# A change to a kernel

A Trainium2 kernel in Tile. Each change is traced through the code before it is run; then its result is given, and at the end why.

## The inputs

From the reference program:

~~~python
D_MODEL = 1024
BATCH = 1
SEQ = 1024
DEPTH = 1
CHUNK = 64
BAND_CHUNKS = 9
ATTN_HEADS = 8
HEAD_DIM = 64
ATTN_WIDTH = ATTN_HEADS * HEAD_DIM
POOL_WINDOWS = (2, 4, 8, 16)
POOL_GROUPS = len(POOL_WINDOWS)
POOL_WIDTH = D_MODEL // 2
POOL_GROUP_DIM = POOL_WIDTH // POOL_GROUPS
MAX_REL_DIST = 256
N_REL = 2 * MAX_REL_DIST + 1
D_FF = 2816
CONV_WIDTH = 3
N_BRANCH = 2
IN_WIDTH = 3 * ATTN_WIDTH + POOL_WIDTH + N_BRANCH * D_MODEL
EPS = 1e-6
kernel_name = "hybrid_chunk_attn_pool_sandwich"
_drawn_inputs = setup_inputs
def setup_inputs(seed: int = 0) -> dict:
    key = jax.random.key(seed)
    ks = jax.random.split(key, 20)
    f32 = jnp.float32
    def nrm(k, shape, s):
        return jax.random.normal(k, shape, f32) * s
    return {
        "x": jax.random.normal(ks[0], (BATCH, SEQ, D_MODEL), f32),
        "norm_mix_pre": 1.0 + nrm(ks[1], (DEPTH, D_MODEL), 0.05),
        "w_in": nrm(ks[2], (DEPTH, D_MODEL, IN_WIDTH), D_MODEL ** -0.5),
        "b_gate": nrm(ks[3], (DEPTH, N_BRANCH * D_MODEL), 0.01),
        "rel_bias": nrm(ks[4], (DEPTH, ATTN_HEADS, N_REL), 0.1),
        "w_attn_out": nrm(ks[5], (DEPTH, ATTN_WIDTH, D_MODEL), ATTN_WIDTH ** -0.5),
        "w_pool_group": nrm(ks[6], (DEPTH, POOL_GROUPS, POOL_GROUP_DIM, POOL_GROUP_DIM), POOL_GROUP_DIM ** -0.5),
        "pool_scale": 1.0 + nrm(ks[7], (DEPTH, POOL_WIDTH), 0.1),
        "w_pool_out": nrm(ks[8], (DEPTH, POOL_WIDTH, D_MODEL), POOL_WIDTH ** -0.5),
        "w_o": nrm(ks[9], (DEPTH, D_MODEL, D_MODEL), D_MODEL ** -0.5),
        "norm_mix_post": 1.0 + nrm(ks[10], (DEPTH, D_MODEL), 0.05),
        "norm_ffn_pre": 1.0 + nrm(ks[11], (DEPTH, D_MODEL), 0.05),
        "w_up": nrm(ks[12], (DEPTH, D_MODEL, 2 * D_FF), D_MODEL ** -0.5),
        "conv_w": nrm(ks[13], (DEPTH, CONV_WIDTH, 2 * D_FF), CONV_WIDTH ** -0.5),
        "conv_b": nrm(ks[14], (DEPTH, 2 * D_FF), 0.01),
        "w_down": nrm(ks[15], (DEPTH, D_FF, D_MODEL), D_FF ** -0.5),
        "norm_ffn_post": 1.0 + nrm(ks[16], (DEPTH, D_MODEL), 0.05),
    }
def setup_inputs(seed=0):
    import zlib
    import numpy as np
    out = dict(_drawn_inputs(seed))
    spreads = {}
    factors = {'b_gate': 8.0, 'rel_bias': 6.42, 'conv_b': 7.049}
    for name, (base, spread) in spreads.items():
        noise = np.random.default_rng([zlib.crc32(name.encode()), seed]).standard_normal(out[name].shape)
        drawn = base * np.exp(spread * noise) if base else spread * noise
        out[name] = __import__('jax').numpy.asarray(drawn.astype(out[name].dtype))
    for name, factor in factors.items():
        out[name] = (out[name] * factor).astype(out[name].dtype)
    return out
~~~

## The kernel

This version passes the check below. Parts that the changes do not touch are left out, as marked.

~~~python
from contextlib import ExitStack
import numpy as np
import concourse.bass as bass
import concourse.tile as tile
from concourse import mybir
from concourse._compat import with_exitstack
from concourse.masks import make_identity
F32 = mybir.dt.float32
F32R = mybir.dt.float32r
AF = mybir.ActivationFunctionType
ALU = mybir.AluOpType
PSUM = bass.MemoryType.PSUM
DRAM = bass.MemoryType.DRAM
P = 128
S = 1024
D = 1024
H = 8
DH = 64
# ... lines 19 to 21 left out
EPS = 1e-6
C_BGATE = 0
C_PSCALE = 16
C_CB = 20
C_CW = 64
C_INV = 196
C_GAIN = 212
NCOL = 220
IN_PAIRS = (
    [(16 + m, 24 + m) for m in range(4)]
    + [(12, 13), (14, 15)]
    + [(8, 9), (10, 11)]
    + [(16 + m, 24 + m) for m in range(4, 8)]
# ... lines 35 to 41 stand in the diff
        if kw.get("space") is not DRAM:
            kw["reuse_waits"] = "tile"
        return st.enter_context(tc.tile_pool(name=name, bufs=bufs, **kw))
    const = pool(ctx, "const", 1)
    rawp = pool(ctx, "rawp", 6)
    wsp = pool(ctx, "wsp", 4)
    dram = ctx.enter_context(tc.tile_pool(name="dram", bufs=1, space=DRAM))
    q_d = dram.tile([4, 2, P, S], F32, name="q_d")
    k_d = dram.tile([4, 2, P, S], F32, name="k_d")
    v_d = dram.tile([4, 2, P, 1024], F32, name="v_d")
    u_d = dram.tile([4, P, S], F32, name="u_d")
    sig_d = dram.tile([16, P, S], F32, name="sig_d")
    tb_d = dram.tile([8, P, S], F32, name="tb_d")
    x1_d = dram.tile([8, P, D], F32, name="x1_d")
    g_d = dram.tile([NG, P, S], F32, name="g_d")
    cv = const.tile([P, NCOL], F32, name="cv")
    ident = const.tile([P, P], F32, name="ident")
    def raw_tile(name):
        return rawp.tile([P, 2048], F32, tag="raw", name=name)
    def split(hi, lo, src, eng=None):
        A.copy(hi, src)
        (eng or V).tensor_tensor(lo, src, hi.bitcast(F32), ALU.subtract)
    def mm3(ps, wh, wl, xh, xl, start, stop):
        n = len(wh)
        for i in range(n):
            for p, (a, b) in enumerate(((wh, xh), (wh, xl), (wl, xh))):
                nc.tensor.matmul(
                    ps, a[i], b[i],
                    start=start and i == 0 and p == 0,
                    stop=stop and i == n - 1 and p == 2,
                    skip_group_check=True,
                )
    def split_w(src, name, eng=None, place=None):
        if place is not None:
            wt = place()
            wh, wl = wt[:, 0], wt[:, 1]
        else:
            wh = wsp.tile([P, 4, P], F32R, tag="wh", name=f"wh_{name}")
            wl = wsp.tile([P, 4, P], F32R, tag="wl", name=f"wl_{name}")
        split(wh, wl, src, eng)
        return wh, wl
    def half_product(raw, X, psp, name, t, tag, evict, ns=1, ws=None, place=None, eng=None):
        w = raw.rearrange("p (f q k c) -> p f q k c", f=2, q=2, k=4)
        acc = [psp.tile([P, 512], F32, tag=tag, name=f"{name}_{f}{t}") for f in range(2)]
        ws = {} if ws is None else ws
        for n in range(ns):
            c = slice(n * 512 // ns, (n + 1) * 512 // ns)
            for i in range(2):
                for f in range(2):
                    if (f, i) not in ws:
                        ws[f, i] = split_w(w[:, f, i], f"{name}_{t}{i}{f}", eng, place)
                    wh, wl = ws[f, i]
                    th, tl = X[i, t]
                    mm3(acc[f][:, c], [wh[:, k] for k in range(4)], [wl[:, k] for k in range(4)],
                        [th[:, k, c] for k in range(4)], [tl[:, k, c] for k in range(4)], i == 0, i == 1)
        for f in range(2):
            evict(f, t, acc[f], None)
    def operands(tp, q, X=None):
        X = X or {}
        T = {f"B{i + 1}{j + 1}": x for (i, j), x in X.items()}
        def sp(name, src, tag=None, cols=False):
            tag = tag or name
            hi = tp.tile([P, 4, 512], F32R, tag=f"{tag}h", name=f"{name}h")
            lo = tp.tile([P, 4, 512], F32R, tag=f"{tag}l", name=f"{name}l")
            for c in range(2):
                s = (slice(None), slice(None), slice(256 * c, 256 * c + 256)) if cols else (
                    slice(None), slice(2 * c, 2 * c + 2))
                split(hi[s], lo[s], src[s], G if name in () else None)
            T[name] = (hi, lo)
            return hi, lo
        def sub(o, a, b, eng):
            for c in range(2):
                s = slice(2 * c, 2 * c + 2)
                eng.tensor_tensor(o[:, s], a[:, s], b[:, s], ALU.subtract)
# ... lines 116 to 129 left out
    class Pair:
        def __init__(self, raw, T, psp, tmp, name, evict, np_=6, eng=G):
            self.early, self.eng = False, eng
# ... lines 133 to 139 left out
        def st(self, n):
            return self.tmp.tile([P, 4, P], F32, tag="S", name=f"{n}_{self.name}", bufs=4)
        def pt(self, n):
            return self.tmp.tile([P, 512], F32, tag="pp", name=f"{n}_{self.name}", bufs=self.np_)
        def bank(self, n):
            return self.psp.tile([P, 512], F32, tag=n, name=f"{n}_{self.name}")
        def prod(self, ps, wsrc, tn, start, n):
            wh, wl = split_w(wsrc, f"{n}_{self.name}")
            th, tl = self.T[tn]
            mm3(ps, [wh[:, i] for i in range(4)], [wl[:, i] for i in range(4)],
                [th[:, i] for i in range(4)], [tl[:, i] for i in range(4)], start, True)
        def first(self):
# ... lines 152 to 171 left out
        def p12(self, w, c1):
            self.early, self.c1 = True, c1
            w = w.rearrange("p (q k c) -> p q k c", q=2, k=4)
            Z = self.bank("m")
            self.prod(Z, w[:, 0], "B11", True, "1")
            A.copy(c1, Z)
            Z = self.bank("m")
            self.prod(Z, w[:, 1], "B21", True, "2")
            self.evict(0, 0, Z, c1)
        def p2(self):
            Z = self.bank("Z")
            self.prod(Z, self.w12, "B21", True, "2")
            self.evict(0, 0, Z, self.c1)
        def p6(self):
            self.u2 = self.pt("u2")
            if self.early:
                self.X = self.bank("X")
# ... lines 189 to 191 left out
            else:
                A.copy(self.u2, self.X)
        def p3(self):
            self.prod(self.Y, self.s4, "B22", False, "3")
            self.evict(0, 1, self.Y, self.u2)
        def p7(self, last):
            self.prod(self.X, self.s3, "T3", False, "7")
            if last:
                self.c7 = self.pt("p7")
                A.copy(self.c7, self.X)
            self.evict(1, 1, self.X, self.c5)
        def p4(self, last):
            X, c = (self.bank("Z"), self.c7) if last else (self.X, self.c1 if self.early else None)
            self.prod(X, self.w22, "T4", last, "4")
            self.evict(1, 0, X, c)
    def run_pair(pair, after, hooks=(), begun=False):
# ... lines 208 to 215 left out
        if after is not None:
            after.first()
# ... lines 218 to 228 left out
    def rstd_of(r, ssq, tmp, n, off=eps):
        v = tmp.tile([P, n], F32, tag="rs_v", name="rs_v")
        s = tmp.tile([P, n], F32, tag="rs_s", name="rs_s")
        a = tmp.tile([P, n], F32, tag="rs_a", name="rs_a")
        V.tensor_scalar(v, ssq, 1.0 / D, off, ALU.mult, ALU.add)
        A.activation(s, ssq, AF.Sqrt, scale=1.0 / D, bias=off)
        V.reciprocal(r, s)
        if n == 1:
            V.scalar_tensor_tensor(a, r, r, v, ALU.mult, ALU.mult)
        else:
            V.tensor_tensor(a, r, r, ALU.mult)
            V.tensor_tensor(a, a, v, ALU.mult)
        V.tensor_scalar(a, a, -0.5, 1.5, ALU.mult, ALU.add)
        V.tensor_tensor(r, r, a, ALU.mult)
    def transpose_to(q, src, t, ps_tile, ev="AA"):
        js = slice((t % 4) * P, (t % 4) * P + P)
        for i in range(2):
            ps = ps_tile()
            for b in range(4):
                c = (4 * i + b) * P
                nc.tensor.transpose(ps[:, b * P:(b + 1) * P], src[:, c:c + P], ident)
            (A.copy if ev[i] == "A" else V.tensor_copy)(
                q[i, t // 4][:, :, js], ps.rearrange("p (k n) -> p k n", k=4))
    mx = [[], []]
    with ExitStack() as ph:
        Tp = pool(ph, "Tp1", 1)
        tmp = pool(ph, "tmp1", 2)
        psp = pool(ph, "ps1", 2, space=PSUM)
        raws = {}
        def load_win(pi):
            raws[pi] = raw_tile(f"win{pi}")
            nc.sync.dma_start(raws[pi], w_in[pi])
        def half_tile(name):
            return tmp.tile([P, 512], F32, tag="pp", bufs=6, name=name)
        def out_tile(f, dt=F32):
            return tmp.tile([P, 512], dt, tag="hl", bufs=4, name=f)
        def two(tag, name):
            return [Tp.tile([P, 4, 512], F32R, tag=tag + x, name=name + x) for x in "hl"]
        XR = {(0, 0): two("T1", "XR00")}
        xts = []
        for n, tag in enumerate(("B11h", "B11l", "B21h", "B21l")):
            x2 = Tp.tile([P, 2, D], F32, tag=tag, name=f"x{n}")
            xts += [x2[:, 0], x2[:, 1]]
        XR[1, 0] = two("T2", "XR10")
        sq = Tp.tile([P, D], F32, tag="B22h", name="sq")
# ... lines 274 to 293 stand in the diff
            nc.sync.dma_start(xts[n], xn[n])
        warm = const.tile([P, 1], F32, name="warm")
        G.memset(warm, 1.0)
        A.activation(warm, warm, AF.Sqrt)
# ... lines 298 to 341 stand in the diff
                V.scalar_tensor_tensor(x, x, gain(i, k), Rb[j], ALU.mult, ALU.mult)
        def evict_first(pi, t):
# ... lines 344 to 350 stand in the diff
        T = {}
        def operand(name, src):
            hi, lo = T[name] = two(name, name)
            for c in range(2):
                s = slice(2 * c, 2 * c + 2)
                split(hi[:, s], lo[:, s], src[:, s])
        def sub(o, a, b):
# ... lines 358 to 372 stand in the diff
                s = slice(512 * t, 512 * t + 512)
                if 8 <= b < 12:
                    if b not in vds:
                        vds[b] = tmp.tile([P, S], F32, tag="o", bufs=4, name=f"vd{b}")
                    d = vds[b][:, s]
                else:
                    d = half_tile(f"d{b}_{t}")
                if add is not None:
                    V.tensor_tensor(d, ps, add, ALU.add)
                elif b < 16:
# ... lines 383 to 391 stand in the diff
                    nc.sync.dma_start(u_d[b - 12][:, s], d)
                else:
                    c = C_BGATE + b - 16
                    A.activation(d, ps if add is None else d, AF.Sigmoid, bias=cv[:, c:c + 1])
                    A.dma_start(sig_d[b - 16][:, s], d)
            return evict
        def values(b):
            for t in range(2):
                pv = psp.tile([P, 512], F32, tag="m", name="vps")
                for i in range(4):
                    c = 512 * t + i * P
                    nc.tensor.transpose(pv[:, i * P:(i + 1) * P], vds[b][:, c:c + P], ident)
                pv = pv.rearrange("p (k h d) -> p k h d", k=4, h=2)
                vt = tmp.tile([P, 4, 2, 2, DH], F32R, tag="o", bufs=4, name="vt")
                split(vt[:, :, :, 0, :], vt[:, :, :, 1, :], pv)
                nc.sync.dma_start(v_d[b - 8, t], vt.bitcast(F32).rearrange("p k h a d -> p (k h a d)"))
        def pooled_load(m):
            u = tmp.tile([P, S], F32, tag="o", name=f"u{m}", bufs=4)
            nc.sync.dma_start(u, u_d[m])
            return u
        def pooled_path(m, u):
            w = POOL_WINDOWS[m]
            src = u
            step = 1
            while step < w:
                dst = tmp.tile([P, S], F32, tag="o", bufs=4, name=f"pl{m}_{step}")
                V.tensor_copy(dst[:, :step], src[:, :step])
                V.tensor_tensor(dst[:, step:], src[:, step:], src[:, :S - step], ALU.add)
                src = dst
                step *= 2
            e = w - 1
            V.tensor_tensor(src[:, :e], src[:, :e], cv[:, C_INV:C_INV + e], ALU.mult)
            V.tensor_tensor(src[:, :e], src[:, :e], u[:, :e], ALU.subtract)
            V.scalar_tensor_tensor(src[:, e:], src[:, e:], 1.0 / w, u[:, e:], ALU.mult, ALU.subtract)
            hi = tmp.tile([P, S], F32R, tag="o", bufs=4, name=f"pdh{m}")
            lo = tmp.tile([P, S], F32R, tag="o", bufs=4, name=f"pdl{m}")
            split(hi, lo, src)
            return hi, lo
        def pooled_out(m, hi, lo):
            wg = tmp.tile([P, P], F32, tag="S", bufs=4, name=f"wg{m}")
            nc.sync.dma_start(wg, w_pg[m])
            wgh = out_tile(f"wgh{m}", F32R)[:, :P]
            wgl = out_tile(f"wgl{m}", F32R)[:, :P]
            split(wgh, wgl, wg)
            for j in range(2):
                s = slice(512 * j, 512 * j + 512)
                ps = psp.tile([P, 512], F32, tag="m", name=f"mxp{m}")
                mm3(ps, [wgh], [wgl], [hi[:, s]], [lo[:, s]], True, True)
                mo = half_tile(f"mo{m}")
                A.activation(mo, ps, AF.Identity, scale=cv[:, C_PSCALE + m:C_PSCALE + m + 1])
                split(*(mx[x][m // 2][:, m % 2, s] for x in range(2)), mo)
        def pair_in(n, eng=G):
            p = Pair(raws.get(n), T, psp, tmp, f"i{n}", evict_in(IN_PAIRS[n]), 6, eng or G)
            return p
        vds, pd = {}, None
        for pi, fb in enumerate(IN_PAIRS):
            for n in (pi + 1, pi + 2):
                if n < len(IN_PAIRS) and n not in raws and pi >= 1 and (pi < 8 or n == pi + 1):
                    load_win(n)
            if pi in (9, 11):
                for x in range(2):
# ... lines 453 to 491 stand in the diff
                for n in (4, 5):
                    w = tmp.tile([P, 1024], F32, tag="o", bufs=4, name=f"w12_{n}")
                    nc.sync.dma_start(w, w_in[n][:, :1024])
                    c = out_tile(f"c1_{n}")
                    wh.append((w, c))
                operand("B11", q[0, 0])
# ... lines 498 to 503 stand in the diff
                nxt.p2()
                operand("T1", q[0, 0])
                early = []
                for n in range(2):
                    p = pair_in(4 + n, None)
                    p.p12(*wh[n])
                    early.append(p)
                    if n == 0:
                        pair.first()
                        sub(q[0, 0], q[1, 1], q[0, 0])
                        operand("T2", q[0, 0])
                pair.sums()
# ... lines 516 to 518 left out
            elif pi == 2:
                nxt.first()
                pair.p6()
                operand("T3", q[0, 1])
                pair.p3()
                sub(q[1, 0], q[1, 0], q[0, 0])
                nxt.sums()
                pair.p7(False)
                operand("T4", q[1, 0])
                nxt.p5()
                pair.p4(False)
                pair = nxt
            else:
                after = early[pi - 3] if 3 <= pi < 5 else pair_in(pi + 1) if pi + 1 < len(IN_PAIRS) else None
                if after is not None and after.early:
# ... lines 534 to 539 stand in the diff
            if pd is not None:
                pooled_out(pi - 9, *pd)
            pd = pooled_path(pi - 8, u) if u is not None else None
    atp = ExitStack()
    ap_ = pool(atp, "atp", 1, side="right")
    ath = ap_.tile([P, 4, S], F32R, name="ath")
    atl = ap_.tile([P, 4, S], F32R, name="atl")
    wrp = pool(atp, "wrp", 2, side="right")
    def load_block(wsrc, m, name):
        wr = wrp.tile([P, 4, P], F32, tag="wr", name=f"wr_{name}{m}")
        nc.sync.dma_start(wr, wsrc[m])
        return wr
    def out_block(wr, m, xh, xl, ps_tile, name, eng=None):
        wh, wl = split_w(wr, f"{name}{m}", eng)
        r = []
        for j in range(2):
            s = slice(512 * j, 512 * j + 512)
            ps = ps_tile(s)
            mm3(ps, [wh[:, i] for i in range(4)], [wl[:, i] for i in range(4)],
                [xh[:, i, s] for i in range(4)], [xl[:, i, s] for i in range(4)], True, True)
            r.append((s, ps))
        return r
    yas = {}
    def load_ya(m):
        st = wrp.tile([P, 2, S], F32, tag="ya", name=f"ya{m}", bufs=3)
        nc.sync.dma_start(st[:, 0], sig_d[m])
        nc.sync.dma_start(st[:, 1], tb_d[m])
# ... lines 567 to 576 stand in the diff
                              v_d[m].rearrange("t p n -> p t n"))
            vvs[m] = vv
        def load_head(h):
# ... lines 580 to 587 stand in the diff
                o = slice(64 * i, 64 * i + 64)
                nc.sync.dma_start(qs[o].bitcast(F32), q_d[m, i][r])
                nc.sync.dma_start(kh[o].bitcast(F32), k_d[m, 0][r])
                nc.sync.dma_start(kl[o].bitcast(F32), k_d[m, 1][r])
            bt = atn.tile([P, 640], F32, tag="bt", name=f"bt{h}")
            nc.sync.dma_start(bt, bias[h])
            e = G if h else V
            e.memset(bt[0:64, 576:640], -1e30)
# ... lines 596 to 603 stand in the diff
            qs, kh, kl, bt = heads[h]
            pes = []
            for a in range(2):
                j = 2 * J + a
                n = min(P * (j + 1), 640)
                k0 = max(0, P * j - 512)
                pst = psS.tile([P, 1024], F32, tag="s", name="pst")
                if n == 640:
                    for c in range(2):
                        for x, kk in enumerate((kh, kl)):
                            nc.tensor.matmul(
                                pst[:, 512 * c:512 * c + 320], qs[:, j * P:(j + 1) * P],
                                kk[:, k0 + 320 * c:k0 + 320 * c + 320],
# ... lines 617 to 619 left out
                else:
                    nn = max(n, 256)
                    for x, kk in enumerate((kh, kl)):
                        nc.tensor.matmul(pst[:, :nn], qs[:, j * P:(j + 1) * P], kk[:, :nn],
# ... lines 624 to 626 left out
                sm = atn.tile([P, 640], F32, tag="sm", name="sm", bufs=3)
                so = sm.rearrange("p (c n) -> p c n", c=2) if n == 640 else sm[:, :n]
                st = atn.tile([P, 4], F32, tag="st", name="st", bufs=6)
                V.tensor_tensor_reduce(so, sv, bv, -1.0, 3e38, ALU.add, ALU.min, st[:, 0:1])
                pe = atn.tile([P, 640], F32, tag="pe", name="pe", bufs=6)
                A.activation(pe[:, :n], sm[:, :n], AF.Exp, scale=-1.0, bias=st[:, 0:1],
                             accum_out=st[:, 1:2])
                V.reciprocal(st[:, 2:3], st[:, 1:2])
                G.tensor_scalar(pe[:, :n], pe[:, :n], st[:, 2:3], 1.0, ALU.mult, ALU.mult)
                pes.append((pe, n // P))
            return pes
        def transposed(J, pes):
# ... lines 639 to 648 left out
            for runs in banks:
                tp = psT.tile([P, 512], F32, tag="t", name="tp")
                c = 0
                for pe, b0, n, s0, a in runs:
                    for b in range(b0, b0 + n):
                        nc.tensor.transpose(tp[:, c * P:(c + 1) * P], pe[:, b * P:(b + 1) * P], ident)
# ... lines 655 to 662 left out
                for c, n, (hi, lo) in moves:
                    split(hi, lo, tp[:, c * P:(c + n) * P].rearrange("p (b q) -> p b q", b=n))
        avs = {}
        def values_of(h, J):
            m, e = h // 2, h % 2
            vv = vvs[m]
# ... lines 669 to 673 left out
            for s in slots:
                kb = 2 * J - 4 + s
                for x, t in enumerate(PT[J % 2]):
# ... lines 677 to 681 left out
            r = slice(64 * e, 64 * e + 64)
            o = slice(64 - 64 * e, 128 - 64 * e)
            sm2 = atn.tile([P, 512], F32, tag="sm2", name="sm2")
            A.copy(sm2[r], f[o])
            V.tensor_tensor(sm2[r], f[r], sm2[r], ALU.add)
            qsl = slice(256 * J - 256, 256 * J + 256)
            split(ath[r, m, qsl], atl[r, m, qsl], sm2[r], G)
        def yb_units():
            for m in range(8):
                sg, wr = ybs[m]
                wh, wl = split_w(wr, f"yb{m}", G if m else V)
                for j in range(2):
                    s = slice(512 * j, 512 * j + 512)
                    ps = psf.tile([P, 512], F32, tag="yb", name="ybp")
                    for i in (0, 2):
                        mm3(ps, [wh[:, k] for k in (i, i + 1)], [wl[:, k] for k in (i, i + 1)],
# ... lines 698 to 700 left out
                        if i == 2:
                            V.tensor_tensor(sg[:, s], ps, sg[:, s], ALU.mult)
                            if j:
                                nc.sync.dma_start(tb_d[m], sg)
                                if m < 6:
                                    load_yb(m + 2)
                        yield
        load_head(0)
        load_yb(0)
        load_pair(0)
        load_head(1)
        load_yb(1)
        PT = []
        for i in range(2):
            pth = atn.tile([P, 6, 256], F32R, name=f"pth{i}", bufs=1)
            ptl = atn.tile([P, 6, 256], F32R, name=f"ptl{i}", bufs=1)
            for t in (pth, ptl):
                G.memset(t[:, 0, 128:256].bitcast(F32), 0.0)
# ... lines 719 to 725 stand in the diff
            if i < len(steps):
                h, J = steps[i]
                if J == 0 and 0 < h < 7:
                    load_head(h + 1)
                    if h % 2:
                        load_pair(h // 2 + 1)
                pend[i] = scores(h, J)
            if 1 <= i <= len(steps):
                transposed(steps[i - 1][1], pend.pop(i - 1))
            for _ in range(NU[i]):
                next(units, None)
            if i >= 2:
                values_of(*steps[i - 2])
        load_ya(0)
        load_ya(1)
        for _ in units:
# ... lines 742 to 746 left out
    mix = [[[(mp if j else home).tile([P, 4, 512], F32R, tag=f"m{i + 1}{x}", name=f"mix{j}{i}{x}")
             for i in range(2)] for x in "hl"] for j in range(2)]
    wopa = pool(mixp, "wopa", 4)
    wo = []
    def load_wo(k2):
        raw = raw_tile(f"wo{k2}")
        nc.sync.dma_start(raw.rearrange("p (k n) -> p k n", k=2),
                          w_o[2 * k2:2 * k2 + 2].rearrange("k p n -> p k n"))
        return raw
    def split_wo(raw, wop, eng=None):
        for k in range(2):
            hi = wop.tile([P, D], F32R, tag="woh", name="woh")
            lo = wop.tile([P, D], F32R, tag="wol", name="wol")
            split(hi, lo, raw[:, k * D:(k + 1) * D], eng)
            wo.append((hi, lo))
    with ExitStack() as ph:
        psy = pool(ph, "psy", 2, space=PSUM)
        wraw = []
        for m in range(8):
# ... lines 766 to 769 left out
            sg, tb, wr = yas[m]
            y = psy.tile([P, S], F32, tag="y", name="y")
            out_block(wr, m, ath, atl, lambda s: y[:, s], "ya", G)
            for s in (slice(0, S),) if m < 7 else (slice(0, 512), slice(512, S)):
                V.tensor_tensor(sg[:, s], y[:, s], sg[:, s], ALU.mult)
                V.tensor_tensor(tb[:, s], sg[:, s], tb[:, s], ALU.add)
# ... lines 776 to 786 left out
    def load_wup(g):
        raws[g] = raw_tile(f"wup{g}")
        nc.sync.dma_start(raws[g], w_up[g])
    q = {(i, j): raw_tile(f"h2_{i}{j}").rearrange("p (k n) -> p k n", k=4)
         for i, j in ((0, 0), (1, 0), (0, 1), (1, 1))}
    psu = pool(upp, "psu", 2, space=PSUM, side="right")
    acc0 = []
    with ExitStack() as ph:
        tmp = pool(ph, "tmp4", 2, side="right")
        psw = pool(ph, "psw", 2, space=PSUM)
        pst4 = pool(ph, "pst4", 2, space=PSUM)
        gp = tmp.tile([P, D], F32, name="gp", bufs=1)
        gf = tmp.tile([P, D], F32, name="gf", bufs=1)
        nc.sync.dma_start(gp, gains[1:2].to_broadcast([P, D]))
        nc.sync.dma_start(gf, gains[2:3].to_broadcast([P, D]))
        xts = {}
        def load_x(t):
            xts[t] = tmp.tile([P, D], F32, tag="xt", name=f"xt{t}", bufs=3)
            nc.sync.dma_start(xts[t], xn[t])
        pss = []
        def norms(t, xt, ps):
            st = tmp.tile([P, 4], F32, tag="st4", name=f"st{t}")
            x1 = tmp.tile([P, D], F32, tag="x1", name=f"x1_{t}", bufs=1)
            tg = tmp.tile([P, D], F32, tag="tg", name=f"tg{t}", bufs=1)
            A.activation(x1, ps, AF.Square, accum_out=st[:, 0:1])
            V.tensor_tensor(tg, ps, gp, ALU.mult)
            rstd_of(st[:, 1:2], st[:, 0:1], tmp, 1)
            V.scalar_tensor_tensor(x1, tg, st[:, 1:2], xt, ALU.mult, ALU.add)
# ... lines 815 to 821 left out
        X = {}
        def first(i):
            hi = home.tile([P, 4, 512], F32R, tag=f"m{i + 1}h", name=f"B{i + 1}1h")
            lo = home.tile([P, 4, 512], F32R, tag=f"m{i + 1}l", name=f"B{i + 1}1l")
# ... lines 826 to 832 left out
        for t in range(8):
            if 0 < t < 7:
                load_x(t + 1)
            xt = xts[t]
            ps = psw.tile([P, D], F32, tag="wo", name=f"wops{t}")
# ... lines 838 to 858 left out
    KH = NG // 2
    CH = (range(0, 4), range(4, 8), range(8, KH))
    blk = {}
    def load_chunk(name, c, place=None):
# ... lines 863 to 869 left out
        if name[0] == "a":
            src = g_d[KH * j + ks[0]:KH * j + ks[0] + n, :, 512 * i:512 * i + 512]
        else:
            src = w_dn[KH * i + ks[0]:KH * i + ks[0] + n, :, 512 * j:512 * j + 512]
        nc.sync.dma_start(t, src.rearrange("k p n -> p k n"))
        blk.setdefault(name, []).extend(t[:, k] for k in range(n))
    def split_a(src, n):
        hi, lo = split_w(src.rearrange("p (k c) -> p k c", k=4), n)
        return hi.rearrange("p k c -> p (k c)"), lo.rearrange("p k c -> p (k c)")
    with ExitStack() as ph:
        Tp = pool(ph, "Tp5", 1)
        tmp = pool(ph, "tmp5", 2)
        psp = pool(ph, "ps5", 2, space=PSUM)
        X, quadrant, rest = operands(Tp, q, X)
# ... lines 884 to 898 left out
        def conv(g, f):
# ... lines 900 to 902 left out
            A.activation(c, hu, AF.Identity, scale=cv[:, C_CW + 88 + b:C_CW + 89 + b],
                         bias=cv[:, C_CB + b:C_CB + b + 1])
# ... lines 905 to 914 left out
        for g in range(NG):
# ... lines 916 to 923 left out
            if g == 0:
# ... lines 925 to 928 left out
                ws = {}
# ... lines 930 to 934 left out
                T = rest()
# ... lines 936 to 957 left out
    with ExitStack() as ph:
# ... lines 959 to 961 left out
        def place(shape, dt, tag, name=None):
# ... lines 963 to 974 left out
        X = [psd.tile([P, 512], F32, name=f"X{t}") for t in range(4)]
        Y = [psd.tile([P, 512], F32, name=f"Y{t}") for t in range(4)]
        def split_b(src, n):
            hi = ring.tile([P, 512], F32R, tag="bh", name=f"bh_{n}")
            lo = ring.tile([P, 512], F32R, tag="bl", name=f"bl_{n}")
# ... lines 980 to 985 left out
        def prod(ps, a, b, n, start, sums=(), ks=range(KH)):
            for k in ks:
                for eng, o, x, y, op in sums:
                    eng.tensor_tensor(o[k], x[k], y[k], op)
                oa, ob = split_a(a[k], f"{n}a{k}"), split_b(b[k], f"{n}b{k}")
                for t in range(4):
                    prod_t(ps, t, [oa], [ob], start and k == 0, k == KH - 1)
        SUB, ADD = ALU.subtract, ALU.add
        with tc.high_priority():
# ... lines 995 to 999 left out
        for t in range(4):
            A.copy(p1[:, t], X[t])
        prod(Y, a12, b21, "p2", True)
        for t in range(4):
            V.tensor_tensor(p1[:, t], Y[t], p1[:, t], ADD)
        prod(Y, a11, b12, "p7", True, ((V, b12, b22, b12, SUB), (V, a11, a11, a21, SUB)))
        for t in range(4):
            A.copy(p7[:, t], Y[t])
        prod(X, a11, b12, "p6", False, ((V, b12, b11, b12, ADD), (V, a11, a22, a11, SUB)))
        u2 = raw_tile("u2").rearrange("p (t n) -> p t n", t=4)
        for t in range(4):
            A.copy(u2[:, t], X[t])
        gp = raw_tile("gp6")
        sq = gp[:, D:D + 512]
        gp = gp[:, :D]
        nc.sync.dma_start(gp, gains[3:4].to_broadcast([P, D]))
        prod(Y, a22, b21, "p4", False, ((V, b21, b21, b12, SUB), (V, a12, a12, a11, SUB)))
        for t in range(4):
            V.tensor_tensor(u2[:, t], Y[t], u2[:, t], ADD)
# ... lines 1019 to 1022 left out
        for t in (4, 6, 0, 2):
            x1 = raw_tile(f"x1_{t}").rearrange("p (t n) -> p t n", t=2)
# ... lines 1025 to 1027 left out
        lt = [place([P, 4, 512], F32R, tag, f"last_{tag}") for tag in ("a22_0", "a22_1", "b21_0", "b21_1")]
        lt = [[x[:, i] for i in range(4)] for x in lt]
        for i, tag in enumerate(("a22_2", "b21_2")):
            x = place([P, 3, 512], F32R, tag, f"last_{tag}")
# ... lines 1032 to 1039 left out
        h = (slice(0, 512), slice(512, 1024))
        def stat(tt, c, src):
            if tt not in st:
                st[tt] = ring.tile([P, 4], F32, tag="st6", name=f"st6_{tt}", bufs=8)
            A.activation(sq, src, AF.Square, accum_out=st[tt][:, c:c + 1])
            if c == 0:
                V.tensor_scalar(st[tt][:, 2:3], st[tt][:, 0:1], 1.0 / D, EPS, ALU.mult, ALU.add)
        def finish(tt, o):
            s = st[tt]
            rstd_of(s[:, 3:4], s[:, 1:2], ring, 1, s[:, 2:3])
            for c in range(2):
                V.scalar_tensor_tensor(o[c], o[c], s[:, 3:4], x1s[tt][:, h[c]], ALU.mult, ALU.add)
                nc.sync.dma_start(out[tt][:, h[c]], o[c])
        for t in range(4):
            for c, x in enumerate((u2, p7)):
                stat(t + 4, c, x[:, t])
                V.tensor_tensor(x[:, t], x[:, t], gp[:, h[c]], ALU.mult)
            finish(t + 4, (u2[:, t], p7[:, t]))
        for t in range(4):
            stat(t, 0, p1[:, t])
            V.tensor_tensor(p1[:, t], p1[:, t], gp[:, h[0]], ALU.mult)
        c12 = place([P, 4, 512], F32, "a21_0", "c12")
        for t in range(4):
            prod_t(X, t, [(lah[i], lal[i]) for i in range(5)],
                   [(lbh[i], lbl[i]) for i in range(5)], False, True)
            stat(t, 1, X[t])
            V.tensor_tensor(c12[:, t], X[t], gp[:, h[1]], ALU.mult)
            if t:
                finish(t - 1, (p1[:, t - 1], c12[:, t - 1]))
        finish(3, (p1[:, 3], c12[:, 3]))
def _layout(inp):
    a = {k: np.asarray(v) for k, v in inp.items()}
    x = a["x"][0]
    r = {}
    r["xn"] = x.reshape(8, P, D)
    r["xt"] = x.reshape(2, 512, 2, 4, P).transpose(2, 0, 4, 3, 1)
    def pairs(w, pr):
        nb = w.shape[1] // P
# ... lines 1078 to 1083 stand in the diff
    r["cols"] = np.concatenate([
        a["b_gate"][0].reshape(16, P),
        a["pool_scale"][0].reshape(4, P), a["conv_b"][0].reshape(44, P), cw, inv,
        a["norm_mix_pre"][0].reshape(8, P)], 0).T
    idx = np.clip(np.arange(P)[:, None] + 512 - np.arange(640)[None, :], -256, 256) + 256
    r["bias"] = a["rel_bias"][0][:, idx]
    def blocks(w):
        return w.reshape(4, P, 8, P).transpose(2, 1, 0, 3)
    r["w_ao"] = blocks(a["w_attn_out"][0])
    r["w_pg"] = a["w_pool_group"][0]
    r["w_po"] = blocks(a["w_pool_out"][0])
    r["w_o"] = a["w_o"][0].reshape(8, P, D)
    r["gains"] = np.concatenate([a["norm_mix_pre"], a["norm_mix_post"], a["norm_ffn_pre"], a["norm_ffn_post"]], 0)
    r["w_up"] = pairs(a["w_up"][0], [(i, NG + i) for i in range(NG)])
    r["w_dn"] = a["w_down"][0].reshape(NG, P, D)
    return {k: np.ascontiguousarray(v) for k, v in r.items()}
def kernel(**inputs):
# ... lines 1101 to 1109 left out
    with tile.TileContext(nc) as tc:
        trunk(tc, *args)
    r = run_bass_kernel_spmd(nc, [arrays], core_ids=[0])
    return r.results[0]["out_0_dram"].reshape(1, S, D)
~~~

## The check

Each version is built for the chip and then run in the instruction-level simulator with its race detector on. The run must end, and the outputs must be finite and agree with the reference within bounds. A version can fail by a data race, a semaphore race, a deadlock, NaN or inf, wrong values, a read of memory that it has not written, or a refusal by the build. The simulator fills memory that was never written with NaN and refuses most reads of bytes that still belong to an earlier tile. Tile gives a tile its slot at its first write; tiles of one tag take their slots in the order in which the code first writes them, while other ready work may be reordered; a deadlock over slots is found when the kernel is built.

## Change 1, to the kernel above

~~~diff
--- before.py
+++ after.py
@@ -35,7 +35,7 @@
     + [(0, 4), (1, 5), (2, 6), (3, 7)]
 )
 @with_exitstack
-def trunk(ctx, tc, xn, xt, w_in, cols, bias, w_ao, w_pg, w_po, w_o, gains, w_up, w_dn, out):
+def trunk(ctx, tc, xn, xt, w_first, w_in, cols, bias, w_ao, w_pg, w_po, w_o, gains, w_up, w_dn, out):
     nc = tc.nc
     A, V, G = nc.scalar, nc.vector, nc.gpsimd
     def pool(st, name, bufs, **kw):
@@ -274,20 +274,18 @@
         Tp.tile([P, D], F32, tag="B22l", name="b22l")
         XR[0, 1] = two("T3", "XR01")
         XR[1, 1] = two("T4", "XR11")
-        wr = [raw_tile(f"win{pi}") for pi in range(2)]
-        wv = [w.rearrange("p (f q k c) -> p f q (k c)", f=2, q=2, k=4) for w in wr]
-        wd = [w_in[pi].rearrange("p (f q n) -> p f q n", f=2, q=2) for pi in range(2)]
+        wr = [raw_tile(f"wfirst{i}").rearrange("p (k n) -> p k n", k=4) for i in range(2)]
         q = {(i, j): raw_tile(f"xq{i}{j}").rearrange("p (k n) -> p k n", k=4)
              for j in range(2) for i in range(2)}
-        nc.sync.dma_start(q[0, 0][:, 0:2], xt[0, 0][:, 0:2])
-        nc.sync.dma_start(cv, cols)
-        nc.sync.dma_start(wv[0][:, 0, 0], wd[0][:, 0, 0])
-        nc.sync.dma_start(q[0, 0][:, 2:4], xt[0, 0][:, 2:4])
-        nc.sync.dma_start(wv[0][:, 1, 0], wd[0][:, 1, 0])
-        nc.sync.dma_start(wv[1][:, :, 0], wd[1][:, :, 0])
-        nc.sync.dma_start(q[1, 0], xt[1, 0])
-        for pi in range(2):
-            nc.sync.dma_start(wv[pi][:, :, 1], wd[pi][:, :, 1])
+        for tag in "mYXZ":
+            psp.tile([P, 512], F32, tag=tag, name=f"bank{tag}")
+        A.dma_start(cv, cols)
+        for c in (slice(0, 1), slice(1, 2), slice(2, 4)):
+            nc.sync.dma_start(q[0, 0][:, c], xt[0, 0][:, c])
+            A.dma_start(wr[0][:, c], w_first[0][:, c])
+        for c in (slice(0, 2), slice(2, 4)):
+            nc.sync.dma_start(q[1, 0][:, c], xt[1, 0][:, c])
+            nc.sync.dma_start(wr[1][:, c], w_first[1][:, c])
         for i in range(2):
             nc.sync.dma_start(q[i, 1], xt[i, 1])
         for n in range(8):
@@ -298,44 +296,36 @@
         make_identity(nc, ident)
         def gain(i, k):
             return cv[:, C_GAIN + 4 * i + k:C_GAIN + 4 * i + k + 1]
-        def split_raw(i, j):
+        def split_raw(i, j, k):
             hi, lo = XR[i, j]
-            for k in range(4):
-                A.activation(hi[:, k], q[i, j][:, k], AF.Identity, scale=gain(i, k))
-                V.scalar_tensor_tensor(lo[:, k], q[i, j][:, k], gain(i, k), hi[:, k].bitcast(F32),
-                                       ALU.mult, ALU.subtract)
+            A.activation(hi[:, k], q[i, j][:, k], AF.Identity, scale=gain(i, k))
+            V.scalar_tensor_tensor(lo[:, k], q[i, j][:, k], gain(i, k), hi[:, k].bitcast(F32),
+                                   ALU.mult, ALU.subtract)
         ws, acc = {}, {}
-        def split_in(pi, i):
-            w = wr[pi].rearrange("p (f q k c) -> p f q k c", f=2, q=2, k=4)
-            place = (lambda: tmp.tile([P, 2, 4, P], F32R, tag="o", name="w0s", bufs=4)) if pi == 0 else None
-            for f in range(2):
-                ws[pi, f, i] = split_w(w[:, f, i], f"i{pi}_{i}{f}", None, place)
-        def half_in(pi, t, i, tag, fs=range(2)):
-            for f in fs:
-                if i == 0:
-                    acc[pi, t, f] = psp.tile([P, 512], F32, tag=tag, name=f"i{pi}_{f}{t}")
-                wh, wl = ws[pi, f, i]
-                th, tl = XR[i, t]
-                mm3(acc[pi, t, f], [wh[:, k] for k in range(4)], [wl[:, k] for k in range(4)],
-                    [th[:, k] for k in range(4)], [tl[:, k] for k in range(4)], i == 0, i == 1)
+        def split_first(i, k):
+            place = (lambda: tmp.tile([P, 2, 4, P], F32R, tag="o", name="w0s", bufs=4)) if i == 0 else None
+            ws[i, k] = split_w(wr[i][:, k].rearrange("p (b c) -> p b c", b=4), f"first{i}{k}", None, place)
+        def bank(b, t, tag):
+            acc[b, t] = psp.tile([P, 512], F32, tag=tag, name=f"i_{b}{t}")
+        def products(bs, t, i, k):
+            wh, wl = ws[i, k]
+            th, tl = XR[i, t]
+            for p, (w, x) in enumerate(((wh, th), (wh, tl), (wl, th))):
+                for b in bs:
+                    nc.tensor.matmul(acc[b, t], w[:, b], x[:, k], start=i == k == p == 0,
+                                     stop=i == 1 and k == 3 and p == 2, skip_group_check=True)
         ssq = tmp.tile([P, 8], F32, tag="ssq", name="ssq", bufs=1)
         rst = tmp.tile([P, 8], F32, tag="rst", name="rst", bufs=1)
         Rb = {}
-        def squares(j):
-            for t in range(4 * j, 4 * j + 4):
-                A.activation(sq, xts[t], AF.Square, accum_out=ssq[:, t:t + 1])
-        def scales(j):
-            s = slice(4 * j, 4 * j + 4)
-            rstd_of(rst[:, s], ssq[:, s], tmp, 4)
-        def spread(j):
-            s = slice(4 * j, 4 * j + 4)
-            bc = tmp.tile([P, 4, P], F32, tag="S", name=f"bc{j}", bufs=4)
-            V.tensor_copy(bc, rst[:, s].unsqueeze(2).to_broadcast([P, 4, P]))
-            ps = psp.tile([P, 512], F32, tag="m", name=f"rps{j}")
-            for t in range(4):
-                nc.tensor.transpose(ps[:, t * P:(t + 1) * P], bc[:, t], ident)
-            Rb[j] = out_tile(f"R{j}")
-            V.tensor_copy(Rb[j], ps)
+        def spread():
+            for j in range(2):
+                bc = tmp.tile([P, 4, P], F32, tag="S", name=f"bc{j}", bufs=4)
+                V.tensor_copy(bc, rst[:, 4 * j:4 * j + 4].unsqueeze(2).to_broadcast([P, 4, P]))
+                ps = psp.tile([P, 512], F32, tag="m", name=f"rps{j}")
+                for t in range(4):
+                    nc.tensor.transpose(ps[:, t * P:(t + 1) * P], bc[:, t], ident)
+                Rb[j] = out_tile(f"R{j}")
+                A.copy(Rb[j], ps)
         def normalise(i, j):
             for k in range(4):
                 x = q[i, j][:, k]
@@ -344,7 +334,7 @@
             for f in range(2):
                 b = IN_PAIRS[pi][f]
                 d = half_tile(f"d{b}_{t}")
-                V.tensor_tensor(d, acc[pi, t, f], Rb[t], ALU.mult)
+                V.tensor_tensor(d, acc[2 * pi + f, t], Rb[t], ALU.mult)
                 c = C_BGATE + b - 16
                 A.activation(d, d, AF.Sigmoid, bias=cv[:, c:c + 1])
                 A.dma_start(sig_d[b - 16][:, 512 * t:512 * t + 512], d)
@@ -358,15 +348,15 @@
             for c in range(2):
                 s = slice(2 * c, 2 * c + 2)
                 V.tensor_tensor(o[:, s], a[:, s], b[:, s], ALU.subtract)
-        def store_split(hd, ld, src, eng, scale=None):
-            hi, lo = out_tile("hi", F32R), out_tile("lo", F32R)
+        def store_split(dst, src, eng, scale=None):
+            d = tmp.tile([P, 2, 512], F32R, tag="o", bufs=4, name="hl")
+            hi, lo = d[:, 0], d[:, 1]
             if scale is None:
                 split(hi, lo, src)
             else:
                 A.activation(hi, src, AF.Copy, scale=scale)
                 V.scalar_tensor_tensor(lo, src, scale, hi.bitcast(F32), ALU.mult, ALU.subtract)
-            eng.dma_start(hd, hi.bitcast(F32))
-            eng.dma_start(ld, lo.bitcast(F32))
+            eng.dma_start(dst.rearrange("a p n -> p a n"), d.bitcast(F32))
         def evict_in(fb):
             def evict(f, t, ps, add):
                 b = fb[f]
@@ -383,9 +373,9 @@
                     A.copy(d, ps)
                 eng = G if fb == IN_PAIRS[-1] else nc.sync
                 if b < 4:
-                    store_split(q_d[b, 0][:, s], q_d[b, 1][:, s], d, eng, DH ** -0.5)
+                    store_split(q_d[b][:, :, s], d, eng, DH ** -0.5)
                 elif b < 8:
-                    store_split(k_d[b - 4, 0][:, s], k_d[b - 4, 1][:, s], d, eng)
+                    store_split(k_d[b - 4][:, :, s], d, eng)
                 elif b < 12:
                     pass
                 elif b < 16:
@@ -453,39 +443,35 @@
                     mx[x].append(rawp.tile([P, 2, S], F32R, tag="raw", name=f"mx{x}{pi}"))
             u = pooled_load(pi - 8) if 8 <= pi < 12 else None
             if pi == 0:
-                split_raw(0, 0)
-                split_in(0, 0)
-                half_in(0, 0, 0, "X")
-                split_in(1, 0)
-                half_in(1, 0, 0, "Y")
-                split_raw(1, 0)
-                split_in(0, 1)
-                half_in(0, 0, 1, "X")
-                split_in(1, 1)
-                half_in(1, 0, 1, "Y")
+                kk = [(i, k) for i in range(2) for k in range(4)]
+                for b, tag in enumerate("XXYY"):
+                    bank(b, 0, tag)
+                for i, k in kk:
+                    split_raw(i, 0, k)
+                    split_first(i, k)
+                    products(range(4), 0, i, k)
                 load_win(2)
                 load_win(3)
-                for i in range(2):
-                    split_raw(i, 1)
-                with tc.high_priority():
-                    for j in range(2):
-                        squares(j)
-                        scales(j)
-                half_in(0, 1, 0, "Z", (0,))
-                spread(0)
-                for n in range(2):
-                    evict_first(n, 0)
-                half_in(0, 1, 0, "Z", (1,))
-                half_in(0, 1, 1, "Z", (0,))
+                for b in range(2):
+                    bank(b, 1, "Z")
+                for i, k in kk:
+                    split_raw(i, 1, k)
+                for t in range(8):
+                    A.activation(sq, xts[t], AF.Square, accum_out=ssq[:, t:t + 1])
+                rstd_of(rst, ssq, tmp, 8)
+                for n, (i, k) in enumerate(kk):
+                    products(range(2), 1, i, k)
+                    if n == 5:
+                        spread()
+                evict_first(1, 0)
                 for i in range(2):
                     normalise(i, 0)
-                spread(1)
-                half_in(0, 1, 1, "Z", (1,))
-                half_in(1, 1, 0, "Y")
-                half_in(1, 1, 1, "Y")
-                for i in range(2):
-                    normalise(i, 1)
-                evict_first(0, 1)
+                evict_first(0, 0)
+                for b in (2, 3):
+                    bank(b, 1, "Y")
+                for b in (2, 3):
+                    for i, k in kk:
+                        products((b,), 1, i, k)
             elif pi == 1:
                 pair, nxt = pair_in(2, V), pair_in(3, V)
                 wh = []
@@ -498,6 +484,9 @@
                 pair.p1()
                 operand("B21", q[1, 0])
                 pair.p2()
+                for i in range(2):
+                    normalise(i, 1)
+                evict_first(0, 1)
                 nxt.p1()
                 evict_first(1, 1)
                 sub(q[0, 0], q[0, 1], q[0, 0])
@@ -534,6 +523,8 @@
                     after.weights(raws[pi + 1])
                 run_pair(pair, after, (), pi < 6)
                 pair = after
+            if pi == 13:
+                A.activation(warm, warm, AF.Exp)
             if 7 <= pi < 9:
                 for b in IN_PAIRS[pi - 1]:
                     values(b)
@@ -567,10 +558,10 @@
         yas[m] = st[:, 0], st[:, 1], load_block(w_ao, m, "ya")
     with ExitStack() as ph:
         atn = pool(ph, "attn", 2)
+        psS = pool(ph, "psS", 2, space=PSUM)
         psT = pool(ph, "psT", 2, space=PSUM)
         psf = pool(ph, "psf", 1, space=PSUM)
-        psS = pool(ph, "psS", 2, space=PSUM)
-        vvs, heads, ybs, sgs = {}, {}, {}, {}
+        vvs, heads, ybs = {}, {}, {}
         def load_pair(m):
             vv = rawp.tile([P, 8, 2, 2, DH], F32R, tag="raw", name=f"vv{m}")
             (G if m else nc.sync).dma_start(vv.bitcast(F32).rearrange("p (t k) h a d -> p t (k h a d)", t=2),
@@ -580,8 +571,6 @@
             m, e = h // 2, h % 2
             r = slice(e * 64, e * 64 + 64)
             qs = atn.tile([P, S], F32R, tag="qs", name=f"qs{h}")
-            if h == 0:
-                sgs[0] = atn.tile([P, S], F32, tag="sg", name="sgb0")
             kh = atn.tile([P, S], F32R, tag="kh", name=f"kh{h}")
             kl = atn.tile([P, S], F32R, tag="kl", name=f"kl{h}")
             for i in range(2):
@@ -596,8 +585,9 @@
             e.memset(bt[64:128, 0:64], -1e30)
             heads[h] = qs, kh, kl, bt
         def load_yb(m):
-            wr = load_block(w_po, m, "yb")
-            sg = sgs[m] if m in sgs else atn.tile([P, S], F32, tag="sg", name=f"sgb{m}")
+            wr = atn.tile([P, 4, P], F32, tag="wy", name=f"wr_yb{m}")
+            nc.sync.dma_start(wr, w_po[m])
+            sg = atn.tile([P, S], F32, tag="sg", name=f"sgb{m}")
             nc.sync.dma_start(sg, sig_d[8 + m])
             ybs[m] = sg, wr
         def scores(h, J):
@@ -719,7 +709,7 @@
                 G.memset(t[:, 5, 0:128].bitcast(F32), 0.0)
             PT.append((pth, ptl))
         units = yb_units()
-        NU = [0, 1, 1, 2] * 7 + [0, 1, 1, 1, 1, 0]
+        NU = [2, 1, 1, 1, 0, 1, 1, 2] + [0, 1, 1, 2] * 5 + [0, 1, 1, 1, 1, 1]
         steps = [(h, J) for h in range(H) for J in range(4)]
         pend = {}
         for i in range(len(steps) + 2):
@@ -1078,6 +1068,8 @@
         w = w.reshape(2, 4, P, nb, P)
         w = w[:, :, :, np.array(pr)]
         return w.transpose(3, 2, 4, 0, 1, 5).reshape(len(pr), P, 2048)
+    r["w_first"] = a["w_in"][0].reshape(2, 4, P, -1, P)[:, :, :, np.array(IN_PAIRS[:2]).ravel()].transpose(
+        0, 2, 1, 3, 4).reshape(2, P, 4, 512)
     r["w_in"] = pairs(a["w_in"][0], IN_PAIRS)
     inv = np.broadcast_to((1.0 / np.arange(1, 17)).astype(np.float32)[:, None], (16, P))
     cw = a["conv_w"][0].reshape(3 * 44, P)
~~~

### Trace

1. Hunks in order.
- Signature gains `w_first`.
- Loads: `wr` is two raw tiles viewed [P,4,512]; four unwritten `bank{tag}` tiles in `psp`; `cv` and `wr[0]` move to the scalar queue.
- `split_raw` per k; `split_first`, `bank`, `products` replace `split_in`, `half_in`; `spread` covers both j.
- `evict_first` indexes `acc[2 * pi + f, t]`.
- `store_split` uses one "o" tile and one DMA; its two callers.
- `pi == 0` reordered; `normalise(i, 1)` and `evict_first(0, 1)` move into `pi == 1`.
- `Exp` on `warm` at `pi == 13`.
- Attention: PSUM pool order, `sgs` removed, tag "wy", new `NU`.
- `_layout` adds `w_first`.

2. Layout. The reshape gives (i, k, p, block, c). `IN_PAIRS[:2]` ravels to 16, 24, 17, 25; the transpose gives (i, p, k, b, c), shape (2,128,4,512). `wr[i][:, k]` is 4 blocks of 128 columns for rows 512i+128k+p. `evict_first`: pi=0 gives blocks 16, 24 with acc 0, 1; pi=1 gives 17, 25 with acc 2, 3. The indices agree. `xt[i, j][p, k]` is feature 512i+128k+p, and `gain(i, k)` is column 212+4i+k, the same rows. The `args` list in `kernel` is left out and unchanged; it served the earlier dictionary, and `w_first` is inserted after "xt" and before "w_in", as in the signature.

3. Loads. Slices 0:1, 1:2, 2:4 cover `q[0,0]` and `wr[0]`; 0:2, 2:4 cover `q[1,0]` and `wr[1]`. All are fp32 to fp32 without cast, legal from the scalar and sync queues. Tag "raw": 2 + 4 = 6 tiles on `rawp` with 6 slots. The `bank{tag}` tiles are never written and take no slot. `psp` is 4 tags × 2 = 8 banks.

4. Accumulation. `start=i == k == p == 0` is true for the first matmul of each b. Do interleaved groups clear each other's bits? The Trainium skill, PSUM — Partial Sum Buffer, warns that a second first-matmul in the same bank × quadrant clears the first group's bits. Each `acc[b, t]` is a [128,512] fp32 tile, a whole 2 KiB bank, so the four clears fall on four banks. Each group receives 8 × 3 = 24 matmuls: hh, hl, lh per (i,k). In the last loop `products((b,), 1, i, k)` starts once per b at (0,0,0).

5. Slots of `ws`. `split_first(0, k)`, k = 0..3, takes four "o" tiles of 2×4×128×4 = 4096 bytes, filling the 4 slots. `split_first(1, k)` takes four "wh" and four "wl" of `wsp`, 4 slots each. All are held until the last loop of `pi == 0`, `products((3,), 1, 1, 3)`. Does that loop need anything behind these slots? It needs the Y banks: acc[2,0], acc[3,0] are released by `evict_first(1, 0)`, which needs `Rb[0]`, two "pp" tiles and `cv`. `Rb[0]` needs "S", "m", "hl" slots, all free, and `rst`. None of these asks for "o", "wh" or "wl"; the first later users (`w12_n`, `pair.p1`) stand in `pi == 1`.

6. Raw slots. `load_win(2)` and `load_win(3)` need the slots of `wfirst0` and `wfirst1`, freed after `split_first(0,3)` and `(1,3)`. They sit on the sync queue after the `xts` loads, so the squares are not held behind them. At `pi == 1`, `load_win` finds 2 and 3 in `raws`. The `q` tiles were already read up to `pi == 2`.

7. `Rb` on "hl", 4 slots. R0, R1, `c1_4`, `c1_5` make 4. R1 now lives to `evict_first(1, 1)`, which already stood in `pi == 1`, so its span ends no later. `wgh`, `wgl` come at pi ≥ 9. `store_split` has left this tag, which lowers demand.

8. Z banks held longer. acc[0,1], acc[1,1] hold both Z slots until `evict_first(0, 1)`, placed after `pair.p2()`. The printed `p2` does `Z = self.bank("Z")`. Is a third Z tile first written while both are held, with the eviction behind it? Tile order of tag Z is acc[0,1], acc[1,1], then the bank of `p1` or `p2`. The body of `p1` is left out. The eviction needs: the matmuls of acc[0,1] and acc[1,1] (finished in `pi == 0`), `Rb[1]` (written in `pi == 0`), `cv`, and two `half_tile` slots of tag "pp". The matmul of `p2` cannot start until a Z slot frees, so everything turns on "pp".

9. Order on "pp". `pair.p2()` calls `self.evict(0, 0, Z, self.c1)`, which in `evict_in` takes `d = half_tile(...)` (pair 2 is blocks 18, 26, so the else branch) and first writes it with `V.tensor_tensor(d, ps, add, ALU.add)`, reading Z. `evict_first(0, 1)` takes `d = half_tile(f"d{b}_{t}")` from the same pool `tmp` and tag "pp", and the code writes it later. Tiles of one tag are first written in code order, so the `d` of `evict_first(0, 1)` cannot be written before the `d` of `p2`. That one needs the Z product of `p2`; the product needs a Z slot; both slots are held by acc[0,1] and acc[1,1], whose only readers are the two `V.tensor_tensor(d, acc[2 * pi + f, t], Rb[t], ALU.mult)` lines of `evict_first(0, 1)`. Free "pp" slots do not help, since the order binds, not the count.

10. Does a constant of the passing code contradict this? `pool(ph, "ps1", 2, space=PSUM)` gives Z two slots. Before the change `evict_first(0, 1)` ended `pi == 0`, so both were free for `p2`; only the Y pair was held into `pi == 1`. One point needs testing: is `pair.p2` the printed method? Line `nxt.p2()` and `pair.p2()` act on `Pair` objects from `pair_in`, and `def p2` with `self.bank("Z")` is printed in that class, using `psp` passed by `pair_in`. The cycle stands on printed lines: Z slot, eviction write on "pp", earlier "pp" write, Z product.

11. Moved `normalise(i, 1)`. It follows `split_raw(i, 1, k)` and precedes `sub(q[0, 0], q[0, 1], q[0, 0])`, the first printed reader of the normalised half. Values are in order.

12. `store_split`. `d` is [P,2,512] fp32r, 4096 bytes, the size of the tag. `dst` is [2,P,512] rearranged to [P,2,512]; the bitcast avoids a cast. It runs at pi ≥ 12, after the last `pooled_path` at pi = 11; `hi`, `lo` of group 3 are released by `pooled_out(3)` at the end of pi = 12, leaving two slots to rotate.

13. `IN_PAIRS` has 4+2+2+4+4 = 16 entries, so pi = 13 occurs; `warm` holds 1.0 and `Exp` gives a finite value.

14. Attention. `NU` has 8 + 20 + 6 = 34 entries for `range(32 + 2)`. Its sum is 9 + 20 + 5 = 34; the leftover is drained by `for _ in units`, and `next(units, None)` tolerates exhaustion. "wy" adds 2 × 2 KiB; the pool total cannot be formed. PSUM sizes are the same in a new order.

15. Weighing. Layout, accumulation and the "o", "wh", "wl", "raw", "hl" slots close. The cycle of steps 8 to 10 holds on every schedule if Z and "pp" keep code order, and it is met at build, before any run. A space refusal from "wy" is only possible. The forecast is a deadlock over slots found by the build.

Verdict before the run: it deadlocks (chance of passing: 22 in 100).

### Result

The version deadlocked.

~~~text
DeadlockException: Deadlock detected!
Tile Z_i2_502 (needed by I-507, InstMatmult from kernel.py::68) is waiting for a slot of tag 'Z' of pool 'ps1' (bufs=2); all of that tag's slots are held by i_01_289, i_11_290.
Tile Y_i2_687 (needed by I-693, InstMatmult from kernel.py::68) is waiting for a slot of tag 'Y' of pool 'ps1' (bufs=2); all of that tag's slots are held by i_21_415, i_31_416.
Tile wh_7_i2_770 (needed by I-772, InstTensorCopy from kernel.py::62) is waiting for a slot of tag 'wh' of pool 'wsp' (bufs=4); all of that tag's slots are held by wh_2_i2_503, wh_2_i3_569, wh_3_i2_742, wh_5_i2_689.
Tile s3_i3_766 (needed by I-769, InstTensorTensor from kernel.py::158) is waiting for a slot of tag 'S' of pool 'tmp1' (bufs=4); all of that tag's slots are held by s1_i3_716, s2_i3_764, s3_i2_683, s4_i3_765.
Tile win8_1150 (needed by I-1151, InstDMACopy from kernel.py::260) is waiting for a slot of tag 'raw' of pool 'rawp' (bufs=6); all of that tag's slots are held by win2_285, win3_287, win4_714, win5_834, win6_940, win7_1045.
If the tiles on a line above must be live at the same time, raise bufs= for their tag or give some of them another tag.
  line 1102, in kernel: with tile.TileContext(nc) as tc:
~~~

## Trying a fix

Steps 8 to 10 found it: Z_i2_502 is the bank of `pair.p2()`, and i_01_289 and i_11_290 are `acc[0, 1]` and `acc[1, 1]`. The Y line follows, because `evict_first(1, 1)` queues behind on "pp". `evict_first(0, 1)` must come before `pair.p2()`.

~~~diff
--- before.py
+++ after.py
@@ -484,8 +484,8 @@
                 pair.p1()
                 operand("B21", q[1, 0])
+                evict_first(0, 1)
                 pair.p2()
                 for i in range(2):
                     normalise(i, 1)
-                evict_first(0, 1)
                 nxt.p1()
                 evict_first(1, 1)
~~~

The two "pp" tiles of `evict_first(0, 1)` now come before the one of `p2`, and its inputs are finished in `pi == 0`, so both Z slots free. No tile is added and `normalise(i, 1)` still precedes its reader. The left-out `p1` likely holds one of six "pp" slots. What remains is a fault the deadlock hid, in the later "o" rotation; a pass is likelier. Chance of passing: 83 in 100.

The patched version passed the check.

The run confirms that moving `evict_first(0, 1)` ahead of `pair.p2()` cures the fault for the check and uncovers no second one; the patched version was not run on a chip. It gives up only the change's placing of that eviction behind `p2`; both moved calls stay in `pi == 1`. The forecast's remark on `p1` guessed at left-out lines, and the pass does not test it.

## Why change 1 failed

The rule that decides is Tile's: tiles of one tag are first written in code order, so an eviction that frees a full tag must not come after one that reads the waiting tile when both make the first write of tiles of a shared tag. Before the change `evict_first(0, 1)` ended `pi == 0`, and both slots came free before `p2` asked for one.

On a chip. The build stops while the instructions are being ordered, so no program exists and nothing reaches a chip.

The trace in hindsight. Steps 8 to 10 decided it. Step 14's sum, "9 + 20 + 5 = 34", stands on recount, but its "leftover" is false: the printed `yb_units` yields 8 × 2 × 2 = 32 times, so 34 calls leave nothing for `for _ in units` to drain. Step 2 rested on the left-out `args` list and step 8 on the left-out body of `p1`. The message settles the latter: `Z_i2_502` sits beside `wh_2_i2_503`, so the blocked tile is the one of `p2`. The patched version keeps tag "wy", so the space doubt of step 15 closes.

To carry over. When the last use of a tile is moved later, in PSUM or in SBUF, list every tile of the same tag first written between the old and new position and count live tiles against `bufs`. If the tag is full, check that the freeing instruction does not depend on the waiting tile, for example through data or because its first write of a tile comes, in code order on a shared tag, after a first write that needs the waiting tile.
